# A change to a kernel

A Trainium2 kernel in raw Bass. Each change is traced through the code before it is run; then its result is given, and at the end why.

## The inputs

From the reference program:

~~~python
D_MODEL = 1024
BATCH = 1
SEQ = 256
DEPTH = 4
CHUNK = 64
N_MIXERS = 3
HEAD_DIM = 64
N_HEADS = D_MODEL // HEAD_DIM
D_FF = -(-8 * D_MODEL // (3 * 256)) * 256
RMS_EPS = 1e-6
ROPE_THETA = 10000.0
RW_DECAY_LORA = max(32, int(round(1.8 * D_MODEL ** 0.5 / 32)) * 32)
RW_AAA_LORA = max(32, int(round(1.8 * D_MODEL ** 0.5 / 32)) * 32)
RW_MV_LORA = max(32, int(round(1.3 * D_MODEL ** 0.5 / 32)) * 32)
RW_GATE_LORA = max(32, int(round(0.6 * D_MODEL ** 0.8 / 32)) * 32)
RW_GN_EPS = HEAD_DIM * 1e-5
SB_QBLOCK = 128
DS_TOPK_MAX = 256
DS_IDX_HEADS = 8
DS_IDX_DIM = 64
DS_QBLOCK = CHUNK
DS_IN_WIDTH = 3 * D_MODEL + DS_IDX_HEADS * DS_IDX_DIM + DS_IDX_DIM + DS_IDX_HEADS
N_RWKV = (DEPTH + 2) // 3
N_SB = (DEPTH + 1) // 3
N_DSA = DEPTH // 3
DEPTH_2 = 2
GRID_W = 64
CTX_LEN = 256
EPS = 1e-6
N_MOD = 9
D_FF_2 = 2816
CONV_A_W = 256
CONV_A_K = 3
SGU_W = 256
SGU_GROUPS = 4
SGU_GROUP_W = SGU_W // SGU_GROUPS
CHUNK_2 = 128
DA_HEADS = 4
DA_HEAD_DIM = 64
CONF_W = 256
def setup_inputs(seed=0):
    out = dict(first_inputs(seed))
    for name, value in second_inputs(seed + 1).items():
        if name != "x":
            out[name + "_2"] = value
    return out
def setup_inputs(seed=0):
    import zlib
    import numpy as np
    out = dict(_drawn_inputs(seed))
    spreads = {}
    factors = {'norm_mix': 3.098,
     'norm_ffn': 3.861,
     'rw_w1': 8.0,
     'rw_w2': 8.0,
     'rw_a0': 3.478,
     'rw_v0': 8.0,
     'rw_v1': 3.573,
     'rw_v2': 3.525,
     'rw_k_k': 5.325,
     'rw_k_a': 3.224,
     'rw_ln_w': 7.197,
     'rw_ln_b': 7.513,
     'ds_q_norm': 8.0,
     'ds_k_norm': 8.0,
     'norm_g_2': 4.588,
     'sgu_b_2': 56.1,
     'lam_p_2': 3.077,
     'subln_g_2': 200.0,
     'conf_db_2': 64.0,
     'conf_ln_g_2': 200.0,
     'conf_ln_b_2': 200.0,
     'final_g_2': 23.686}
    for name, (base, spread) in spreads.items():
        noise = np.random.default_rng([zlib.crc32(name.encode()), seed]).standard_normal(out[name].shape)
        drawn = base * np.exp(spread * noise) if base else spread * noise
        out[name] = jnp.asarray(drawn.astype(out[name].dtype))
    for name, factor in factors.items():
        out[name] = (out[name] * factor).astype(out[name].dtype)
    return out
~~~

## The kernel

This version passes the check below. Parts that the changes do not touch are left out, as marked.

~~~python
from contextlib import ExitStack, contextmanager
import numpy as np
import concourse.bass as bass
import concourse.mybir as mybir
F32 = mybir.dt.float32
F32R = mybir.dt.float32r
ACT = mybir.ActivationFunctionType
ALU = mybir.AluOpType
AX_X = mybir.AxisListType.X
P = 128
S = 256
TT = S // P
D = 1024
C = D // P
H = 16
DH = 64
# ... lines 17 to 19 left out
CHUNK = 64
NCH = S // CHUNK
L_W, L_A, L_G, L_V = 64, 64, 160, 32
# ... lines 23 to 57 left out
    def after(self, eng, sem, n=1):
        have = self.at(eng, sem) + n
        self.start(eng, sem, have)
        if (sem, name_of(eng)) in self.turns:
            i, per = self.turns[sem, name_of(eng)]
            assert have > 0
            return i * per + have
        return have if have > 0 else None
# ... lines 66 to 72 left out
        for sem, k in per.items():
# ... lines 74 to 93 left out
    return Projection(name, C, [(w, 0, 0, 1, 0, operand)], by_chunk=True)
def pair(name, w_a, col_a, kc_a, w_b, col_b, kc_b, n_out, operand_a, operand_b):
    return Projection(name, n_out // P, [(w_a, col_a, 0, kc_a, 0, operand_a), (w_b, col_b, 0, kc_b, 1, operand_b)])
def constants():
# ... lines 98 to 101 left out
    parts["ident"] = p == f
    parts["headones"] = p // DH == f // DH
    half = DH // 2
    rot = np.zeros((P, P))
    for m in range(P):
        if m % DH < half:
            rot[m + half, m] = -1.0
        else:
            rot[m - half, m] = 1.0
# ... lines 111 to 119 left out
    inv = (1.0 / (np.float32(10000.0) ** (np.arange(half, dtype=np.float32) / np.float32(half)))).astype(np.float32)
    ang = (np.arange(S, dtype=np.float32)[None, :] * inv[np.arange(P) % half][:, None]).astype(np.float32)
# ... lines 122 to 129 left out
    j, i = np.arange(P)[:, None] % CHUNK, np.arange(CHUNK)[None, :]
# ... lines 131 to 137 left out
    parts["carry"] = np.broadcast_to(t % CHUNK != 0, (P, S))
    at, cols, n = {}, [], 0
    for name, a in parts.items():
        a = np.asarray(a, np.float32)
        at[name] = (n, a.shape[1])
        cols.append(a)
        n += a.shape[1]
    return np.ascontiguousarray(np.concatenate(cols, axis=1)), at
# ... lines 146 to 162 left out
def build(nc, a, out, CONST_AT):
# ... lines 164 to 168 left out
    ADA_FIRST = ADA_GROUPS - 4 * NCH
    ADA_SETS = 3
    with ExitStack() as ctx:
        place = [-(-nc.sbuf_base // 64) * 64]
        def sb(name, cols, dt=F32, at=None):
            off = place[0] if at is None else at
            t = nc.alloc_sbuf_tensor_at(name, [P, cols], dt, offset=off)
            if at is None:
                place[0] += -(-cols * 4 // 64) * 64
            return t
        def sem(name):
            return ctx.enter_context(nc.semaphore(name))
        def v3(t, n=S):
            return t[:, :].rearrange("p (c t) -> p c t", t=n)
# ... lines 183 to 189 left out
        CTX = sb("CTX", C * S)
# ... lines 191 to 206 left out
        W = []
# ... lines 208 to 219 left out
        VF = sb("VF", C * S)
        l_at = place[0]
        lw1, la1, lg1, lv1 = sb("lw1", C * L_W), sb("la1", C * L_A), sb("lg1", C * L_G), sb("lv1", C * L_V)
        lwa2 = sb("lwa2", D)
        lg2 = sb("lg2", D)
        lgv2 = sb("lgv2", D)
        BRH, BRL = sb("BRH", 10 * S, F32R, at=l_at), sb("BRL", 10 * S, F32R, at=l_at + 10 * S * 4)
        assert place[0] <= nc.sbuf_usable_end, (place[0], nc.sbuf_usable_end)
        bank = [ctx.enter_context(nc.psum_tensor(f"bank{i}", [P, 512], F32)) for i in range(8)]
        def const(name):
            o, n = CONST_AT[name]
            return cst[:, o:o + n]
        VEC_v, VEC2_v = v3(VEC, AW)[:, :, AW - NV:AW], v3(VEC2, NV2)
# ... lines 233 to 237 left out
        after, repeat = counts.after, counts.repeat
        const_landed = sem("const_landed")
        rows_landed = sem("rows_landed")
        x_rows_landed = sem("x_rows_landed")
        rows2_landed = sem("rows2_landed")
        const_rest_landed = sem("const_rest_landed")
        diag_ready = sem("diag_ready")
        rstd_ready = sem("rstd_ready")
        h_copied = sem("h_copied")
        centre_made = sem("centre_made")
        centred = sem("centred")
        centred_taken = sem("centred_taken")
        centre_squares = sem("centre_squares")
        spread_ready = sem("spread_ready")
        bonus_gated = sem("bonus_gated")
        gate_scaled = sem("gate_scaled")
        y_gated = sem("y_gated")
        keys_ready = sem("keys_ready")
        blend_ready = sem("blend_ready")
        bonus_ready = sem("bonus_ready")
        mixed_ready = sem("mixed_ready")
        lora_landed = sem("lora_landed")
# ... lines 260 to 280 left out
        dve_step = sem("dve_step")
        act_step = sem("act_step")
        out_landed = sem("out_landed")
        head_in = sem("head_in")
# ... lines 285 to 313 left out
        y_taken = sem("y_taken")
# ... lines 315 to 368 left out
        AH_v, AL_v = v3(AH, AW), v3(AL)
        A = (AH_v[:, :, 0:S], AL_v)
        A_SHIFTED = (AH_v[:, :, 0:S + 2], AL_v)
        OUT = (v3(OUTH), v3(OUTL))
        HID = (v3(HH), v3(HL))
        BR = (v3(BRH), v3(BRL))
# ... lines 375 to 386 left out
        for layer in range(DEPTH):
# ... lines 388 to 393 left out
            elif layer % 3 == 1:
# ... lines 395 to 462 left out
        def load_panel(sp, g, s, slot, k=0):
# ... lines 464 to 521 left out
        def act_round(act, g, q):
            slot, n = (g.p0 + q) % RING, g.panels[q % g.pps][3] * g.width
            act.wait_ge(raw_landed[slot], after(act, raw_landed[slot], 16))
            act.activation(whi[slot][:, 0:n], raw[slot][:, 0:n], ACT.Copy).then_inc(hi_ready, 1)
# ... lines 526 to 623 left out
        def act_high_parts(act, name, until):
            f = FFN[name]
            for c in range(high_made[0], until):
# ... lines 627 to 631 left out
                if f.gain is None:
                    dst, made = (SQLAST[:, :], last_square) if c == C - 1 else (SQUARE, hi_part)
                    act.activation(dst, xc, ACT.Square).then_inc(made, 1)
# ... lines 635 to 638 left out
                act.activation(AH_v[:, c, 0:S], xc, ACT.Copy, scale=f.gain(c)).then_inc(hi_part, 1)
                if c == C - 1:
                    act.activation(SQLAST[:, :], xc, ACT.Square).then_inc(last_square, 1)
# ... lines 642 to 680 left out
        def act_squares(act, x, until):
            for c in range(squared[0], until):
                o = slice(c * S, (c + 1) * S)
                act.activation(W[8][:, o], x[:, o], ACT.Square).then_inc(squares_ready, 1)
# ... lines 685 to 790 left out
        def act_norm(act, x, h=None, shift=None):
# ... lines 792 to 797 left out
            for c in range(C):
# ... lines 799 to 802 left out
                else:
                    act.activation(o, i, ACT.Copy).then_inc(hi_part, 1)
# ... lines 805 to 809 left out
        def dve_norm(dve, x, gain, h, shift=None, to_operand=True):
# ... lines 811 to 822 left out
            for c in range(C):
                o = slice(c * S, (c + 1) * S)
# ... lines 825 to 944 left out
        def pe_heads(pe, mat, src, chunks=C, first=4, ready=head_in):
# ... lines 946 to 951 left out
        def dve_heads(dve, take, chunks=C, first=4):
            for c in range(0, chunks, 2):
                dve.wait_ge(head_sums, after(dve, head_sums))
                n = min(2, chunks - c) * S
                op = take(slice(c * S, c * S + n), bank[first + c // 2][:, 0:n])
# ... lines 957 to 964 left out
        RW_H, RW_D, RW_XA, RW_XB, RW_R, RW_K, RW_A, RW_CUM, RW_G = W[0], W[1], W[2], CTX, W[3], W[4], W[6], W[7], W[8]
        RW_T, KEPT = W[8], LAM
        RW_Q, RW_P, RW_B, RW_Y, RW_BONUS = W[3], W[0], W[1], W[4], W[2]
        lora_wa, lora_g, lora_gv = silu[0], silu[1], hid
        WEND = sb("WEND", C * NCH)
# ... lines 970 to 972 left out
        BC = sb("BC", 2 * C * S, at=w_at[6])[:, :].rearrange("p (c n s t) -> p c n s t", n=NCH, s=2, t=CHUNK)
# ... lines 974 to 976 left out
        PAST = const("past")
        KK_MIN = 1e-24
        HALF = [slice(h * Q4 // 2, (h + 1) * Q4 // 2) for h in range(2)]
        INV_BANKS = [(bank[0], bank[3], bank[2]), (bank[1], bank[6], bank[4])]
        GRAM_BANKS = [(bank[3], bank[2]), (bank[6], bank[4])]
        OUT_BANKS, STATE_BANKS = (bank[5], bank[4]), (bank[2], bank[6])
        ADA_BANK = bank[7]
# ... lines 984 to 996 stand in the diff
                parts.append(("v", RW_XA, lv1, L_V))
            return parts + [("g", RW_XB, lg1, L_G)]
        def sp_lora(sp, j):
            for t, w, n in ((lw1, "rw_w1", L_W), (la1, "rw_a1", L_A), (lg1, "rw_g1", L_G)):
                sp.dma_start(t[:, :].rearrange("p (c m) -> p c m", m=n),
# ... lines 1002 to 1013 stand in the diff
        def pe_lora_in(pe, part, first=False):
            name, x, w1, n = part
# ... lines 1016 to 1030 stand in the diff
            return bank[1:4] if name == "g" else bank[4:8]
        def pe_lora_out(pe, part, act_known=False):
            name = part[0]
            banks = lora_banks(name)
            if not act_known:
                pe.wait_ge(lora_act, after(pe, lora_act))
            for t in range(C):
                if t >= len(banks):
                    pe.wait_ge(lora_taken, after(pe, lora_taken))
                o, cols = banks[t % len(banks)][:, 0:S], slice(t * P, (t + 1) * P)
                if name == "w":
                    mm = pe.matmul(o, lwa2[0:64, cols], lora_wa[0:64, :], start=True, stop=True)
# ... lines 1043 to 1052 stand in the diff
            act_lora_out(act, part, j)
        def act_lora_mid(act, part):
            name = part[0]
            act.wait_ge(lora_mid, after(act, lora_mid))
            if name == "w":
                op = act.activation(lora_wa[0:64, :], bank[4][0:64, 0:S], ACT.Tanh)
# ... lines 1059 to 1068 stand in the diff
            dst = {"w": RW_CUM, "a": RW_A, "v": RW_XA, "g": RW_G}[name]
            banks = lora_banks(name)
            for t in range(C):
                act.wait_ge(lora_out, after(act, lora_out))
                o, i = dst[:, t * S:(t + 1) * S], banks[t % len(banks)][:, 0:S]
                if name == "g":
                    op = act.activation(o, i, ACT.Copy)
                else:
                    b = vec("rw_v0", 0, t) if name == "v" else vec(f"rw_{name}0", j, t)
                    op = act.activation(o, i, ACT.Sigmoid, bias=b)
# ... lines 1079 to 1085 left out
        def act_entry(act, layer):
# ... lines 1087 to 1092 left out
            def high(c):
                act.wait_ge(mixed_ready, after(act, mixed_ready))
                act.activation(AH_v[:, c, 0:S], rw_mixed(c), ACT.Copy).then_inc(hi_part, 1)
            for c in range(C):
# ... lines 1097 to 1099 left out
                act.activation(RW_H[:, c * S:(c + 1) * S], rw_h(c), ACT.Copy).then_inc(h_copied, 1)
# ... lines 1101 to 1165 left out
        def act_rwkv(act, layer):
# ... lines 1167 to 1178 left out
            for c in range(C):
                cs, scale = slice(c * S, (c + 1) * S), vec("rw_k_k", j, c)
                act.activation(RW_P[:, cs], RW_K[:, cs], ACT.Copy, scale=scale)
                op = act.activation(RW_B[:, cs], RW_K[:, cs], ACT.Square, scale=scale)
# ... lines 1183 to 1188 left out
            for c in range(C):
                cs = slice(c * S, (c + 1) * S)
# ... lines 1191 to 1206 left out
            for ch in range(NCH):
                act.wait_ge(turned_ready, after(act, turned_ready))
                act.activation(VS[0][DH:P, :], bank[1][DH:P, :], ACT.Copy)
                act.activation(VS[1][0:DH, :], bank[1][0:DH, :], ACT.Copy).then_inc(turned_taken, 1)
                if ch < NCH - 1:
                    act.wait_ge(turned_ready, after(act, turned_ready))
                    act.activation(TBC[0], bank[1][:, :], ACT.Copy)
                    act.activation(TBC[1], bank[0][:, :], ACT.Copy).then_inc(turned_taken, 1)
                for lv in range(1, 6):
                    for h, banks in zip(HALF, INV_BANKS):
# ... lines 1217 to 1220 left out
                        act.activation(o, i, ACT.Copy).then_inc(inv_half_taken, 1)
                    if lv == 2:
                        act.wait_ge(rhs_ready, after(act, rhs_ready))
                        act.activation(RHS, bank[5][:, :], ACT.Copy).then_inc(rhs_taken, 1)
                    if ch == 1 and lv < 5:
                        if lv == 1:
                            act.wait_ge(bonus_gated, after(act, bonus_gated))
                        for c in (2 * lv - 2, 2 * lv - 1):
                            cs = slice(c * S, (c + 1) * S)
                            op = act.activation(RW_G[:, cs], RW_G[:, cs], ACT.Copy, scale=vec("rw_ln_w", layer // 3, c))
                        if lv == 4:
                            op.then_inc(gate_scaled, 1)
                for h, banks in zip(HALF, INV_BANKS):
                    act.wait_ge(sol_ready, after(act, sol_ready))
                    for s, r in enumerate((slice(0, DH), slice(DH, P))):
                        act.activation(VS[s][r, h], banks[0][r, h], ACT.Copy, scale=-1.0).then_inc(sol_taken, 1)
# ... lines 1237 to 1260 stand in the diff
                act.activation(SPREAD[p][:, :], SPREAD[p][:, :], ACT.Ln, bias=eps[:, 2:3], scale=1.0 / DH).then_inc(act_step, 1)
            for p in range(4):
                act.wait_ge(act_step, after(act, act_step))
                act.activation(SPREAD[p][:, :], SPREAD[p][:, :], ACT.Exp, scale=-0.5).then_inc(root_ready, 1)
            for p in range(4):
                act.wait_ge(y_gated, after(act, y_gated))
                act.activation(OUTH[:, pairs[p]], SPREAD[p][:, :], ACT.Copy).then_inc(hi_part, 1)
            act_round(act, out_panels, 3)
            act_panels(act, f"rw{layer}.out")
        def pe_ada_half(pe, rnd, half, ps):
            for j in range(RING):
# ... lines 1272 to 1274 left out
                if half == 0:
                    pe.wait_ge(landed, after(pe, landed, 16))
                c = quarter * (ADA_ROWS // P) + half
                mm = pe.matmul(ps[32 * row:32 * row + 32, :], cond[:, 32 * c:32 * c + 32], data[:, half * ADA_N:(half + 1) * ADA_N],
                               start=c == 0, stop=c == C - 1)
                if half == ADA_ROWS // P - 1:
                    mm.then_inc(direct_used, 1)
        def pe_ada_turn(pe, ps, groups):
            n = 32 * groups
            pe.wait_ge(ada_rows, after(pe, ada_rows))
            for k in range(ADA_N // P):
                mm = pe.transpose(ps[:, k * P:k * P + n], ada_tok[0:n, k * P:(k + 1) * P], const("ident")[0:n, 0:n])
            mm.then_inc(ada_turned, 1)
        def act_ada_rows(act, ps, groups):
            act.wait_ge(direct_used, after(act, direct_used, RING * groups))
            act.activation(ada_tok[0:32 * groups, :], ps[0:32 * groups, :], ACT.Copy).then_inc(ada_rows, 1)
        def act_ada_place(act, l, ps, first, groups):
# ... lines 1292 to 1294 left out
            for g in range(groups):
                op = act.activation(o[:, g], ps[:, :].rearrange("p (k m) -> p k m", k=k)[:, :, 32 * g:32 * g + 2], ACT.Copy)
            op.then_inc(ada_ready, 1)
        def pe_ada_start(pe, layer):
# ... lines 1299 to 1301 left out
            def ada_round(rnd):
                for half in range(2):
                    pe_ada_half(pe, rnd, half, bank[0])
# ... lines 1305 to 1307 left out
        def pe_scan(pe, layer):
            V = rw_values(layer)
            halves = [[(c, slice(DH * hh, DH * hh + DH)) for c in range(C // 2 * h, C // 2 * (h + 1)) for hh in range(2)]
# ... lines 1311 to 1313 left out
            SIDES = (slice(0, DH), slice(DH, 2 * DH))
            def other(r):
                return SIDES[1 - r.start // DH]
            def fill():
                ch, v = visits[0] // VISITS, visits[0] % VISITS
                visits[0] += 1
                if v in ADA_VISITS:
                    if ch and v == 0:
                        pe.wait_ge(ada_ready, after(pe, ada_ready))
                    n = ADA_VISITS.index(v)
                    pe_ada_half(pe, ADA_FIRST + RING * ch + n // 2, n % 2, ADA_BANK)
# ... lines 1325 to 1330 stand in the diff
                    return t[r, c * S + ch * CHUNK:c * S + (ch + 1) * CHUNK]
                def sq(t, c, r):
                    return t[r, c * DH:(c + 1) * DH]
                last = ch == NCH - 1
# ... lines 1335 to 1338 left out
                def crossed(o, stat, mov, c):
                    for r, x in zip(SIDES, SIDES[::-1]):
                        mm = pe.matmul(sq(o, c, x), stat(c, r), mov(c, r), start=True, stop=True)
                    return mm
                def of(t):
# ... lines 1344 to 1356 stand in the diff
                    if ch:
                        pe.wait_ge(state_ready, after(pe, state_ready))
                    if ch and h:
                        pe.wait_ge(y_taken, after(pe, y_taken, 2))
# ... lines 1361 to 1364 left out
                if ch:
                    for c, r in heads:
                        mm = pe.matmul(sq(bank[5], c, r), tok(RW_P, c, r), sq(STATE, c, r), start=c == 0, stop=False)
# ... lines 1368 to 1370 left out
                if not last:
                    for c, r in heads:
                        mm = pe.matmul(bank[1 - SIDES.index(r)][:, c * DH:(c + 1) * DH], keys(c, r), eye(c, r), start=True, stop=True)
                    mm.then_inc(turned_ready, 1)
                fill()
                for lv in range(1, 6):
# ... lines 1377 to 1399 left out
                    if lv == 2:
                        if ch:
                            pe.wait_ge(side_done, after(pe, side_done))
                        for c, r in heads:
                            x, s = other(r), SIDES.index(r)
                            mm = pe.matmul(sq(bank[5], c, r), GPQ[s][x, c, 0, :], sq(VS[s], c, x), start=not ch and c == 0, stop=c == C - 1)
# ... lines 1406 to 1414 left out
                if ch:
                    for h in range(2):
                        for c, r in halves[h]:
                            mm = pe.matmul(sq(OUT_BANKS[h], c, r), sq(STATE, c, r), tok(RW_Q, c, r), start=c in firsts, stop=False)
                        mm.then_inc(side_done, 1)
                for h in range(2):
                    fill()
                    if ch:
                        pe.wait_ge(side_done, after(pe, side_done))
                    pe.wait_ge(sol_taken, after(pe, sol_taken, 2))
                    for c, r in halves[h]:
                        s = SIDES.index(r)
                        mm = pe.matmul(sq(OUT_BANKS[h], c, r), VS[s][:, c * DH:(c + 1) * DH], GPQ[s][:, c, 1, :],
                                       start=not ch and c in firsts, stop=c in lasts)
# ... lines 1429 to 1435 left out
            assert visits[0] == NCH * VISITS
            pe.wait_ge(ada_ready, after(pe, ada_ready))
        def pe_rwkv(pe, layer):
# ... lines 1439 to 1442 left out
            pe.wait_ge(lora_landed, after(pe, lora_landed, 16 * (9 if layer else 7)))
# ... lines 1444 to 1457 left out
            pe_heads(pe, const("headones"), RW_B, ready=keys_ready)
            for s in range(2, 6):
                tile(s)
            pe_heads(pe, const("headones"), RW_B)
# ... lines 1462 to 1464 left out
            for rnd in range(ADA_FIRST):
                ada_round(rnd)
            pe_lora_out(pe, parts[-1], act_known=True)
            pe_ada_turn(pe, bank[0], ADA_FIRST)
# ... lines 1469 to 1489 stand in the diff
                tile(s)
        def dve_scan(dve, layer):
            def masked(dst, src, mask):
                return dve.tensor_tensor(dst.rearrange("p (c t) -> p c t", t=DH), src.rearrange("p (c t) -> p c t", t=DH),
                                         const(mask).unsqueeze(1).to_broadcast([P, dst.shape[1] // DH, DH]), ALU.mult)
            def eye_minus(t):
                v = t.rearrange("p (c t) -> p c t", t=DH)
                return dve.scalar_tensor_tensor(v, v, -1.0, const("eye64").unsqueeze(1).to_broadcast([P, C, DH]),
                                                ALU.mult, ALU.add)
            wend = WEND[:, :].rearrange("p (c n) -> p c n", n=NCH)
            for ch in range(NCH):
# ... lines 1501 to 1505 left out
                for h in range(2):
                    dve.wait_ge(gram_ready, after(dve, gram_ready))
                    for s, r in enumerate((slice(0, DH), slice(DH, P))):
                        g = GRAM_BANKS[h][s][r, :].rearrange("p (c k t) -> p c k t", k=2, t=DH)[:, :, 0, :]
                        y = IY[r, HALF[h]].rearrange("p (c t) -> p c t", t=DH)
                        op = dve.tensor_tensor(y, g, const("upper0")[r, :].unsqueeze(1).to_broadcast([DH, C // 2, DH]), ALU.mult)
# ... lines 1512 to 1523 left out
                for lv in range(1, 6):
# ... lines 1525 to 1534 left out
                    if ch == 0 and lv < 5:
                        if lv == 1:
                            dve.wait_ge(lora_taken, after(dve, lora_taken, 8))
                        for c in (2 * lv - 2, 2 * lv - 1):
                            cs = slice(c * S, (c + 1) * S)
                            op = dve.scalar_tensor_tensor(RW_BONUS[:, cs], RW_BONUS[:, cs], vec("rw_ln_b", layer // 3, c),
                                                          RW_G[:, cs], ALU.add, ALU.mult)
# ... lines 1542 to 1550 stand in the diff
                    if ch == NCH - 1:
                        continue
                    src = STATE_BANKS[k][:, h]
                    if ch:
                        dve.tensor_tensor(STATE[:, h], STATE[:, h], src, ALU.add).then_inc(dve_step, 1)
                        dve.wait_ge(dve_step, after(dve, dve_step))
                        src = STATE[:, h]
                    dve.tensor_tensor(STATE[:, h].rearrange("p (c t) -> p c t", t=DH), src.rearrange("p (c t) -> p c t", t=DH),
                                      wend[:, cs, ch:ch + 1].to_broadcast([P, C // 2, DH]), ALU.mult).then_inc(state_ready, 1)
                    dve.wait_ge(state_ready, after(dve, state_ready))
            dve.wait_ge(head_in, after(dve, head_in, 2))
        def dve_rwkv(dve, layer):
            j = layer // 3
            V = rw_values(layer)
            dve_entry(dve, layer)
            def mixed(k, dst):
                for c in range(C):
                    cs = slice(c * S, (c + 1) * S)
# ... lines 1569 to 1596 left out
            kk, b, t = RW_P, RW_B, RW_T
            def blended_value(s, j, banks):
                o, first, ps = V[:, s * S:(s + 1) * S], VF[:, s * S:(s + 1) * S], banks[0][:, 0:S]
# ... lines 1600 to 1604 left out
            tile = dve_tiles(dve, f"rw{layer}.v", blended_value if layer else take_copy(dve, V), by_hand=True)
# ... lines 1606 to 1609 left out
            for c in range(C):
                cs = slice(c * S, (c + 1) * S)
                op = dve.tensor_tensor_scan(RW_CUM[:, cs], const("carry"), RW_CUM[:, cs], 0.0, ALU.mult, ALU.add)
# ... lines 1613 to 1620 left out
            for c in range(C):
                cs = slice(c * S, (c + 1) * S)
                op = dve.scalar_tensor_tensor(b[:, cs], RW_R[:, cs], vec("rw_r_k", j, c), RW_K[:, cs], ALU.mult, ALU.mult)
            op.then_inc(head_in, 1)
            dve.wait_ge(head_in, after(dve, head_in))
# ... lines 1626 to 1638 left out
            dve_heads(dve, lambda s, ps: dve.tensor_tensor(RW_BONUS[:, s], ps, V[:, s], ALU.mult)).then_inc(bonus_ready, 1)
# ... lines 1640 to 1642 left out
            g64 = [x[:, :].rearrange("p (g t) -> p g t", t=CHUNK) for x in (kk, RW_CUM)]
            dve.tensor_tensor(g64[0][:, :, 1:CHUNK], g64[0][:, :, 1:CHUNK], g64[1][:, :, 0:CHUNK - 1], ALU.mult)
            dve.tensor_copy(WEND[:, :].unsqueeze(2), g64[1][:, :, CHUNK - 1:CHUNK])
            dve.tensor_tensor(RW_Q[:, :], RW_R[:, :], RW_CUM[:, :], ALU.mult).then_inc(dve_step, 1)
            dve.wait_ge(dve_step, after(dve, dve_step))
            for s, r in enumerate((slice(0, DH), slice(DH, P))):
                for side, t in ((s, b), (1 - s, RW_K)):
                    grown, t = (x[r, :].rearrange("p (c n t) -> p c n t", n=NCH, t=CHUNK) for x in (RW_XB, t))
# ... lines 1651 to 1664 stand in the diff
            for p in range(4):
                dve.wait_ge(root_ready, after(dve, root_ready))
                dve.tensor_tensor(SPREAD[p][:, :], SPREAD[p][:, :], yc[:, pairs[p]], ALU.mult).then_inc(dve_step, 1)
                dve.wait_ge(dve_step, after(dve, dve_step))
                dve.tensor_tensor(SPREAD[p][:, :], SPREAD[p][:, :], RW_BONUS[:, pairs[p]], ALU.add).then_inc(y_gated, 1)
# ... lines 1670 to 1686 left out
        def head_rows(hd):
            return slice(DH * (hd % 2), DH * (hd % 2) + DH), hd // 2
        def pe_sb(pe):
# ... lines 1690 to 1700 left out
            def later(hd):
                pe.wait_ge(later_in, after(pe, later_in))
                m, o = SB_MASKED[hd % 4], bank[6 + hd % 2]
                for st in range(TT):
                    for qt in range(st, TT):
                        for kt in range(st, qt + 1):
                            at = [SB_AT[x] + (qt - x) * P for x in (st, kt)]
                            mm = pe.matmul(o[:, at[0]:at[0] + P], const("after") if kt == st else ones[:, :],
# ... lines 1709 to 1722 left out
            pairs = [(hd, hd + 1) for hd in range(0, H, 2)]
            tile = pe_panels(pe, "sb.v", fills=0, by_hand=True)
            for st in range(G["sb.v"].steps):
                tile(st)
                if st == 1:
                    pe.wait_ge(bank_free, tiles_of("sb.k"))
                    for hd in pairs[0]:
                        scores(hd)
            for g, pair_ in enumerate(pairs):
# ... lines 1732 to 1735 left out
                if g + 1 < len(pairs):
                    for hd in pairs[g + 1]:
# ... lines 1738 to 1740 left out
                if g:
                    for hd in pair_:
                        later(hd)
                    for hd in pairs[g - 1]:
                        output(hd)
            for hd in pairs[-1]:
# ... lines 1747 to 1750 left out
        def act_sb(act):
# ... lines 1752 to 1754 left out
            pairs = [(hd, hd + 1) for hd in range(0, H, 2)]
# ... lines 1756 to 1766 left out
            for st in range(G["sb.v"].steps):
                tile(st)
                if st == 1:
                    softplus(pairs[0])
            for g, pair_ in enumerate(pairs):
                if g + 1 < len(pairs):
                    softplus(pairs[g + 1])
# ... lines 1774 to 1779 left out
        def dve_sb(dve, layer):
# ... lines 1781 to 1783 left out
            def masked(hd):
# ... lines 1785 to 1789 left out
                dve.tensor_tensor(SB_MASKED[b], SB_SP[b], const("earlier"), ALU.mult).then_inc(later_in, 1)
# ... lines 1791 to 1797 left out
            def weights(hd):
                dve.wait_ge(att_raw, after(dve, att_raw))
                o = SB_LOG[hd % 8]
                dve.tensor_tensor(o, o, const("earlier"), ALU.mult).then_inc(att_ready, 1)
            def store(pair_):
                dve.wait_ge(heads_out, after(dve, heads_out))
                c = pair_[0] // 2
                cs = slice(c * S, (c + 1) * S)
# ... lines 1806 to 1810 left out
            pairs = [(hd, hd + 1) for hd in range(0, H, 2)]
            tile = dve_tiles(dve, "sb.v", take_tokens(dve, VT_[:, :].rearrange("p (a m) -> p a m", m=D)), by_hand=True)
            for st in range(G["sb.v"].steps):
                tile(st)
                if st == 1:
                    for hd in pairs[0]:
                        masked(hd)
            for g, pair_ in enumerate(pairs):
                for hd in pair_:
                    logits(hd)
                if g + 1 < len(pairs):
                    for hd in pairs[g + 1]:
# ... lines 1823 to 1854 left out
        def pe_ds(pe):
# ... lines 1856 to 1876 left out
            def square_sums(squares):
                pe.wait_ge(head_in, after(pe, head_in))
# ... lines 1879 to 1884 left out
            for st in range(C):
# ... lines 1886 to 1888 left out
                if st == 2:
                    pe.wait_ge(head_in, after(pe, head_in))
# ... lines 1891 to 1909 left out
            for st in range(G["ds.v"].steps):
# ... lines 1911 to 1915 left out
                if st == 2:
                    pe.wait_ge(head_in, after(pe, head_in))
# ... lines 1918 to 1920 left out
            def turn(hd):
# ... lines 1922 to 1946 left out
        def act_ds(act):
            act_norm(act, X, W[0])
            act_panels(act, "ds.qi")
            def squares_of(n):
                g = G[f"ds.{n}"]
                def square(st, j, k):
                    act.activation(DS_SQ[n][:, st * S:(st + 1) * S], bank[(g.t0 + j * g.tiles) % RING][:, 0:S],
                                   ACT.Square).then_inc(ds_squared, 1)
# ... lines 1955 to 1994 left out
            def turned(hd):
# ... lines 1996 to 1998 left out
                act.activation(DS_PT[hd % 2], bank[6 + hd % 2][:, :], ACT.Copy).then_inc(att_turned_taken, 1)
# ... lines 2000 to 2005 left out
        def dve_ds(dve, layer):
# ... lines 2007 to 2019 left out
            def rotated(t, chunks=C):
                dve_heads(dve, lambda c, ps: dve.tensor_tensor(t[:, c], ps, t[:, c], ALU.add), chunks).then_inc(head_in, 1)
                dve.wait_ge(head_in, after(dve, head_in))
            def normed(t):
# ... lines 2024 to 2027 left out
                op.then_inc(head_in, 1)
                dve.wait_ge(head_in, after(dve, head_in))
# ... lines 2030 to 2058 left out
            def selected():
                dve.tensor_tensor(SC2, SC2, SC, ALU.is_equal).then_inc(dve_step, 1)
                dve.wait_ge(dve_step, after(dve, dve_step))
                dve.tensor_scalar(SEL, SC2, HIDE, None, ALU.mult).then_inc(head_in, 1)
                dve.wait_ge(head_in, after(dve, head_in))
# ... lines 2064 to 2073 left out
            dve.memset(SC, 0.0).then_inc(head_in, 1)
            dve.wait_ge(head_in, after(dve, head_in))
# ... lines 2076 to 2173 left out
        def sp_setup(sp):
            sp.dma_start(cst[:, 0:IDENT], a["const"][:, 0:IDENT]).then_inc(const_landed, 16)
# ... lines 2176 to 2188 left out
        def sp_const_rest(sp):
            sp.dma_start(cst[:, IDENT:], a["const"][:, IDENT:]).then_inc(const_rest_landed, 16)
# ... lines 2191 to 2210 left out
        def pe_small_tables(pe):
# ... lines 2212 to 2214 left out
            pe.transpose(bank[5][:, 2 * NV2:2 * NV2 + 12], ROWS3[0:12, :], const("ident")[0:12, 0:12]).then_inc(vec_turned, 1)
# ... lines 2216 to 2234 left out
                op = dve.tensor_scalar(STD[:, tt * P:(tt + 1) * P], const("ident"), X_INV[:, tt:tt + 1], None, ALU.mult)
# ... lines 2236 to 2254 left out
        def pe_turn_out(pe, src):
            pe.wait_ge(turn_in, after(pe, turn_in))
            for k in range(4):
                tt, half = k // 2, k % 2
# ... lines 2259 to 2286 left out
        def pe_lambda(pe):
            pe.wait_ge(lam_in, after(pe, lam_in))
            pe.matmul(bank[6][:, 0:2], const("headones"), LAM[:, 2:4], start=True, stop=True).then_inc(lam_sums, 1)
# ... lines 2290 to 2299 left out
        def dve_modulation(dve, l):
            dve.wait_ge(ada_ready, (1 + NCH) * (l + 1))
# ... lines 2302 to 2326 left out
        for layer in range(DEPTH):
# ... lines 2328 to 2356 left out
        def pe_ffn_turning(pe, name, turn=None):
# ... lines 2358 to 2373 left out
        def dve_ffn_turning(dve, name, l, turn=None):
# ... lines 2375 to 2412 left out
        def pe_total(pe, src, ps, chunks=2):
            pe.wait_ge(head_in, after(pe, head_in))
# ... lines 2415 to 2417 left out
        def dve_layer_norm(dve, t, ps):
            def centre():
# ... lines 2420 to 2425 left out
                dve.tensor_tensor(LN_SQ, t, t, ALU.mult).then_inc(head_in, 1)
                dve.wait_ge(head_in, after(dve, head_in))
# ... lines 2428 to 2442 left out
        def pe_diff(pe, s):
# ... lines 2444 to 2455 left out
            def turn(u):
# ... lines 2457 to 2472 left out
        def act_diff(act, s):
# ... lines 2474 to 2483 left out
            def copied(u):
# ... lines 2485 to 2487 left out
                act.activation(DAT[u % 2][:, 0:nk], bank[6][:, 0:nk], ACT.Copy).then_inc(da_copied, 1)
# ... lines 2489 to 2531 left out
        def pe_mix(pe, l, s):
# ... lines 2533 to 2544 left out
            def turn_v():
                pe.wait_ge(head_in, after(pe, head_in))
# ... lines 2547 to 2572 left out
            scores, turn, output = pe_diff(pe, s)
# ... lines 2574 to 2601 left out
        def act_mix(act, l, s):
# ... lines 2603 to 2610 left out
            act.activation(t, t, ACT.Sigmoid).then_inc(glu_ready, 1)
# ... lines 2612 to 2626 left out
            def copy_weights():
                act.wait_ge(sgu_turned, after(act, sgu_turned))
                act.activation(SGWT, bank[5][:, :], ACT.Copy).then_inc(sgu_copied, 1)
            def copy_v():
                act.wait_ge(sgu_turned, after(act, sgu_turned))
                act.activation(V_TOK, bank[6][:, :], ACT.Copy).then_inc(sgu_copied, 1)
# ... lines 2633 to 2647 left out
            for n, b in enumerate(MERGE_ORDER[0:3]):
                tile = gated(b, by_hand=True)
                for st in range(C):
# ... lines 2651 to 2660 left out
                    if i == last:
                        act.wait_ge(da_stored, after(act, da_stored, NU))
                        act.activation(W[6][:, 0:4 * S], DO, ACT.Square).then_inc(da_squared, 1)
# ... lines 2664 to 2678 left out
        def take_angles(dve, dst, sine):
            def take(st, j, banks):
                ps, cs = banks[0][:, 0:S], slice(st * S, (st + 1) * S)
                dve.tensor_tensor(sine[:, cs], ps, const("sin_axial"), ALU.mult)
                dve.tensor_tensor(dst[:, cs], ps, const("cos_axial"), ALU.mult).then_inc(bank_free, 1)
            return take
        def dve_mix(dve, l, s):
# ... lines 2686 to 2746 left out
            def signalled():
                dve.memset(da_top[:, 0:1], 0.0).then_inc(head_in, 1)
                dve.wait_ge(head_in, after(dve, head_in))
# ... lines 2750 to 2771 left out
            def normed():
                divide().then_inc(head_in, 1)
                dve.wait_ge(head_in, after(dve, head_in))
# ... lines 2775 to 3038 left out
~~~

## The check

Each version is built for the chip and then run in the instruction-level simulator with its race detector on. The run must end, and the outputs must be finite and agree with the reference within bounds. A version can fail by a data race, a semaphore race, a deadlock, NaN or inf, wrong values, a read of memory that it has not written, or a refusal by the build. The simulator fills memory that was never written with NaN and refuses most reads of bytes that still belong to an earlier tile.

## Change 1, to the kernel above

~~~diff
--- before.py
+++ after.py
@@ -984,13 +984,15 @@
         VISITS = 1 + 5 * 4 + 4 + 1
         ADA_VISITS = (0, 4, 8, 12, 15, 18, 20, 23)
         CENTRE = sb("CENTRE", P, at=a_at)
-        CENTRED, SPREAD = bank[0:4], bank[4:8]
+        SPREAD = bank[4:8]
         FIRST_TILES = 3
         cond = sb("cond", C * 32)
         ada_tok = sb("ada_tok", ADA_N, at=a_at + C * AW * 4)
         both = [sb(f"both{l}", N_MOD * C * 2) for l in range(D2)]
         def rw_values(layer):
             return VF if layer == 0 else W[5]
+        def y_squares(layer):
+            return W[5] if layer == 0 else VF
         def lora_parts(layer):
             parts = [("w", RW_XB, lw1, L_W), ("a", RW_XB, la1, L_A)]
             if layer:
@@ -1002,12 +1004,12 @@
                                             a[w][j].rearrange("(c p) m -> p c m", p=P)).then_inc(lora_landed, 16)
             sp.dma_start(lwa2[0:64, :], a["rw_w2"][j]).then_inc(lora_landed, 16)
             sp.dma_start(lwa2[64:128, :], a["rw_a2"][j]).then_inc(lora_landed, 16)
-            sp.dma_start(lg2[:, :], a["rw_g2"][j][0:P, :]).then_inc(lora_landed, 16)
-            sp.dma_start(lgv2[0:32, :], a["rw_g2"][j][P:L_G, :]).then_inc(lora_landed, 16)
+            sp.dma_start(lg2[0:L_G // 2, :], a["rw_g2"][j][0:L_G // 2, :]).then_inc(lora_landed, 16)
+            sp.dma_start(lgv2[0:L_G // 2, :], a["rw_g2"][j][L_G // 2:L_G, :]).then_inc(lora_landed, 16)
             if j:
                 sp.dma_start(lv1[:, :].rearrange("p (c m) -> p c m", m=L_V),
                                             a["rw_v1"][j - 1].rearrange("(c p) m -> p c m", p=P)).then_inc(lora_landed, 16)
-                sp.dma_start(lgv2[32:64, :], a["rw_v2"][j - 1]).then_inc(lora_landed, 16)
+                sp.dma_start(lg2[96:P, :], a["rw_v2"][j - 1]).then_inc(lora_landed, 16)
         def pe_lora(pe, part, first=False):
             pe_lora_in(pe, part, first)
             pe_lora_out(pe, part)
@@ -1016,15 +1018,15 @@
             pe.wait_ge(lora_in, after(pe, lora_in))
             if not first:
                 pe.wait_ge(lora_taken, after(pe, lora_taken, 4))
-            base = {"w": 0, "a": 64, "v": 32, "g": 0}[name]
-            m = min(n, P)
+            base = {"w": 0, "a": 64, "v": 96, "g": 0}[name]
+            m = n if n <= P else n // 2
             w3 = w1[:, :].rearrange("p (c m) -> p c m", m=n)
             for c in range(C):
                 mm = pe.matmul(bank[4][base:base + m, 0:S], w3[:, c, 0:m], x[:, c * S:(c + 1) * S],
                                start=c == 0, stop=c == C - 1)
             if n > P:
                 for c in range(C):
-                    mm = pe.matmul(bank[5][0:n - P, 0:S], w3[:, c, P:n], x[:, c * S:(c + 1) * S],
+                    mm = pe.matmul(bank[5][0:n - m, 0:S], w3[:, c, m:n], x[:, c * S:(c + 1) * S],
                                    start=c == 0, stop=c == C - 1)
             mm.then_inc(lora_mid, 1)
         def lora_banks(name):
@@ -1043,10 +1045,11 @@
                 elif name == "a":
                     mm = pe.matmul(o, lwa2[64:128, cols], lora_wa[64:128, :], start=True, stop=True)
                 elif name == "v":
-                    mm = pe.matmul(o, lgv2[32:64, cols], lora_gv[32:64, :], start=True, stop=True)
+                    mm = pe.matmul(o, lg2[96:P, cols], lora_gv[96:P, :], start=True, stop=True)
                 else:
-                    pe.matmul(o, lg2[:, cols], lora_g[:, :], start=True, stop=False)
-                    mm = pe.matmul(o, lgv2[0:32, cols], lora_gv[0:32, :], start=False, stop=True)
+                    half = slice(0, L_G // 2)
+                    pe.matmul(o, lg2[half, cols], lora_g[half, :], start=True, stop=False)
+                    mm = pe.matmul(o, lgv2[half, cols], lora_gv[half, :], start=False, stop=True)
                 mm.then_inc(lora_out, 1)
         def act_lora(act, part, j):
             act_lora_mid(act, part)
@@ -1059,10 +1062,11 @@
             elif name == "a":
                 op = act.activation(lora_wa[64:128, :], bank[4][64:128, 0:S], ACT.Copy)
             elif name == "v":
-                op = act.activation(lora_gv[32:64, :], bank[4][32:64, 0:S], ACT.Copy)
+                op = act.activation(lora_gv[96:P, :], bank[4][96:P, 0:S], ACT.Copy)
             else:
-                act.activation(lora_g[:, :], bank[4][:, 0:S], ACT.Sigmoid)
-                op = act.activation(lora_gv[0:32, :], bank[5][0:32, 0:S], ACT.Sigmoid)
+                half = slice(0, L_G // 2)
+                act.activation(lora_g[half, :], bank[4][half, 0:S], ACT.Sigmoid)
+                op = act.activation(lora_gv[half, :], bank[5][half, 0:S], ACT.Sigmoid)
             op.then_inc(lora_act, 1)
         def act_lora_out(act, part, j):
             name = part[0]
@@ -1237,24 +1241,23 @@
                 act_ada_rows(act, ADA_BANK, 4)
                 for k, h in enumerate(HALF):
                     act.wait_ge(chunk_out, after(act, chunk_out))
-                    act.activation(v3(RW_Y)[:, k * C // 2:(k + 1) * C // 2, ch * CHUNK:(ch + 1) * CHUNK],
-                                   OUT_BANKS[k][:, h].rearrange("p (c t) -> p c t", t=CHUNK),
-                                   ACT.Copy).then_inc(y_taken if ch < NCH - 1 else head_in, 1)
+                    o = OUT_BANKS[k][:, h].rearrange("p (c t) -> p c t", t=CHUNK)
+                    square, y = (v3(t)[:, k * C // 2:(k + 1) * C // 2, ch * CHUNK:(ch + 1) * CHUNK]
+                                 for t in (y_squares(layer), RW_Y))
+                    if ch == NCH - 1:
+                        act.activation(square, o, ACT.Square).then_inc(centre_squares, 1)
+                        act.activation(y, o, ACT.Copy).then_inc(head_in, 1)
+                    else:
+                        act.activation(y, o, ACT.Copy)
+                        act.activation(square, o, ACT.Square).then_inc(y_taken, 1)
                 act_ada_place(act, layer // 3, ADA_BANK, ADA_FIRST + 4 * ch, 4)
             out_panels = G[f"rw{layer}.out"]
             pairs = [slice(2 * p * S, 2 * (p + 1) * S) for p in range(4)]
-            def squared_pair(p):
-                act.wait_ge(centred, after(act, centred))
-                act.activation(RW_B[:, pairs[p]], CENTRED[p][:, :], ACT.Square).then_inc(centre_squares, 1)
             for slot in range(RING):
                 counts.start(act, raw_landed[slot], 16 * out_panels.p0 // RING)
             act_round(act, out_panels, 0)
             act.activation(log_probe[:, :], eps[:, 2:3], ACT.Ln)
-            squared_pair(0)
-            squared_pair(1)
             act_round(act, out_panels, 1)
-            squared_pair(2)
-            squared_pair(3)
             act_round(act, out_panels, 2)
             for p in range(4):
                 act.wait_ge(spread_ready, after(act, spread_ready))
@@ -1325,6 +1328,7 @@
                 elif v == VISITS - 1:
                     pe_ada_turn(pe, ADA_BANK, 4)
             pe.wait_ge(scan_in, after(pe, scan_in))
+            pe.wait_ge(centre_made, after(pe, centre_made))
             pe.wait_ge(ada_ready, after(pe, ada_ready))
             for ch in range(NCH):
                 def tok(t, c, r):
@@ -1344,13 +1348,15 @@
                     return lambda c, r: tok(t, c, r)
                 def eye(c, r):
                     return const("ident")[r, r]
+                def centred(c, r):
+                    return CENTRE[r, r]
                 def keys(c, r):
                     return BC[r, c, ch].rearrange("p s t -> p (s t)")
                 def queries(c, r):
                     return PQ[r, :, c * S + ch * CHUNK:c * S + (ch + 1) * CHUNK]
                 for c in range(C):
                     mm = straight(bank[0], of(RW_P), lambda c, r: BC[r, c, ch, SIDES.index(r), :], c)
-                    turn = crossed(bank[1], of(V), eye, c)
+                    turn = crossed(bank[1], of(V), centred, c)
                 mm.then_inc(gram_ready, 1)
                 turn.then_inc(turned_ready, 1)
                 for h in range(2):
@@ -1469,21 +1475,14 @@
             pe.wait_ge(lora_taken, after(pe, lora_taken, 3))
             pe.wait_ge(bonus_ready, after(pe, bonus_ready))
             pe_scan(pe, layer)
-            pe.wait_ge(centre_made, after(pe, centre_made))
+            pe.wait_ge(y_taken, after(pe, y_taken, 2))
             for p in range(4):
                 if p % 2 == 0:
-                    pe.wait_ge(head_in, after(pe, head_in))
+                    pe.wait_ge(centre_squares, after(pe, centre_squares))
                 for c in range(2):
                     cs = slice((2 * p + c) * S, (2 * p + c + 1) * S)
-                    mm = pe.matmul(CENTRED[p][:, c * S:(c + 1) * S], CENTRE[:, :], RW_Y[:, cs], start=True, stop=True)
-                mm.then_inc(centred, 1)
-            for p in range(4):
-                pe.wait_ge(centre_squares, after(pe, centre_squares))
-                for c in range(2):
-                    cs = slice((2 * p + c) * S, (2 * p + c + 1) * S)
-                    mm = pe.matmul(SPREAD[p][:, c * S:(c + 1) * S], const("headones"), RW_B[:, cs], start=True, stop=True)
+                    mm = pe.matmul(SPREAD[p][:, c * S:(c + 1) * S], const("headones"), y_squares(layer)[:, cs], start=True, stop=True)
                 mm.then_inc(spread_ready, 1)
-            pe.wait_ge(centred_taken, after(pe, centred_taken, 4))
             pe_first_tiles(pe, f"rw{layer}.out", FIRST_TILES)
             tile = pe_panels(pe, f"rw{layer}.out", by_hand=True, chunked=True)
             for s in range(FIRST_TILES, C):
@@ -1542,9 +1541,6 @@
                         if lv == 4:
                             op.then_inc(bonus_gated, 1)
                             dve.wait_ge(bonus_gated, after(dve, bonus_gated))
-                    elif ch == 0:
-                        dve.scalar_tensor_tensor(CENTRE[:, :], const("headones"), -1.0 / DH, const("ident"),
-                                                 ALU.mult, ALU.add).then_inc(centre_made, 1)
                 for k, h in enumerate(HALF):
                     dve.wait_ge(chunk_out, after(dve, chunk_out))
                     cs = slice(k * C // 2, (k + 1) * C // 2)
@@ -1651,14 +1647,16 @@
                     op = dve.tensor_tensor(BC[r, :, :, side, :], t, grown, ALU.mult)
             op.then_inc(scan_in, 1)
             dve.wait_ge(scan_in, after(dve, scan_in))
+            dve.scalar_tensor_tensor(CENTRE[:, :], const("headones"), -1.0 / DH, const("ident"),
+                                     ALU.mult, ALU.add).then_inc(centre_made, 1)
             dve_scan(dve, layer)
-            yc = RW_P
+            yc = W[1]
             pairs = [slice(2 * p * S, 2 * (p + 1) * S) for p in range(4)]
             dve.wait_ge(gate_scaled, after(dve, gate_scaled))
             for p in range(4):
-                dve.wait_ge(centre_squares, after(dve, centre_squares))
-                dve.tensor_tensor(yc[:, pairs[p]], CENTRED[p][:, :], RW_G[:, pairs[p]], ALU.mult).then_inc(centred_taken, 1)
-            dve.wait_ge(centred_taken, after(dve, centred_taken, 4))
+                op = dve.tensor_tensor(yc[:, pairs[p]], RW_Y[:, pairs[p]], RW_G[:, pairs[p]], ALU.mult)
+            op.then_inc(dve_step, 1)
+            dve.wait_ge(dve_step, after(dve, dve_step))
             def low(p):
                 dve.wait_ge(hi_part, after(dve, hi_part))
                 dve.tensor_tensor(OUTL[:, pairs[p]], SPREAD[p][:, :], OUTH[:, pairs[p]], ALU.subtract).then_inc(operand_ready, 2)
~~~

### Trace

1. The diff in order.
   - `CENTRED` (banks 0-3) goes. `SPREAD = bank[4:8]` stays.
   - `y_squares(layer)` is new: `W[5]` in layer 0, `VF` in layer 3.
   - `sp_lora`: gate weights split 80 + 80 rows into `lg2[0:80]` and `lgv2[0:80]`; value weights move to `lg2[96:P]`.
   - `pe_lora_in`, `pe_lora_out`, `act_lora_mid`: matching slices, "v" at partition 96, "g" as 80 + 80.
   - `act_rwkv`: each chunk gives a Square and a Copy from `OUT_BANKS`; semaphores `y_taken`, `centre_squares`, `head_in`. `squared_pair` goes, and the wait on `centred` with it.
   - `pe_scan`: waits for `centre_made`; the value turn multiplies by `CENTRE[r, r]`.
   - `pe_rwkv`: the centring matmuls go, and with them waits on `head_in` (two) and `centred_taken`. A wait `y_taken` +2 arrives; `centre_squares` is waited at p = 0 and p = 2.
   - `dve_scan`, `dve_rwkv`: `CENTRE` is made before the scan; `yc = W[1]`, read from `RW_Y`; the waits on `centre_squares` and `centred_taken` go.

2. Lora weights. L_G = 160, so `L_G // 2` = 80: rows 0-79 and 80-159, all of `rw_g2`. Value weights take 32 rows at 96-127 of `lg2`. Rows 80-95 are never written, and `lg2[half, cols]` and `lg2[96:P, cols]` never read them. The DMA count stays 7, plus 2 if `j`, matching `16 * (9 if layer else 7)`. This closes.

3. Lora matmuls. For "g", n = 160 > 128, so m = 80: bank 4 gets `w3[:, c, 0:80]`, bank 5 gets `w3[:, c, 80:160]`, 80 rows. For "v", m = 32 and the output is bank 4 at 96:128. Both operands of the second "v" matmul start at 96, and the Trainium skill's tensor-engine page lists 0/32/64/96 as tile positions. ACT writes `lora_gv[96:P, :]` before `lora_act`, which PE waits on. No mismatch is found.

4. Does centring V give the centred output? The turn computes V^T (tokens x dims) times `CENTRE[r, r]`, which is I - 1/64 on a 64x64 block. The triangular solve and state products act on tokens and keys, leaving the value dimension as a free index, so the subtraction of the head mean carries through. The bonus uses uncentred `V[:, s]`, as it did. The arithmetic closes.

5. `CENTRE` lifetime. DVE writes it after `scan_in` and increments `centre_made` once per rwkv layer; PE waits once in `pe_scan` before chunk 0. It lies at `a_at`, over AH. The V tiles that read AH must be complete before DVE forms `RW_BONUS` from V, which precedes this write. The old write fell in chunk 0 at lv 5 with the contents needed after the scan, so chunks 1-3 already had to leave those bytes alone. This closes as far as printed.

6. Squares destination. In layer 0, V is `VF` and squares go to `W[5]`; in layer 3, V is `W[5]` and squares go to `VF`. The blend's `VF` reads by DVE precede `scan_in`, which precedes `chunk_out`, which ACT waits on. Any scratch in lines left out that serves both layers while V is live would have to avoid both buffers, since each holds V once. No fault is found.

7. Banks of the spread. `OUT_BANKS` = (bank 5, bank 4). In the last chunk ACT reads bank 5 twice, then bank 4 twice:
   - `act.activation(square, o, ACT.Square).then_inc(centre_squares, 1)`
   - `act.activation(y, o, ACT.Copy).then_inc(head_in, 1)`

   PE's p = 0 writes `SPREAD[0]` = bank 4 after only one `centre_squares`. Could that meet ACT's reads of bank 4? Something before p = 0 must order both Copies ahead; the sole candidate is the new wait `pe.wait_ge(y_taken, after(pe, y_taken, 2))`. Its count has to be formed.

8. Increments of `y_taken`, NCH = 4. The printed code raises it only in the `else` branch, once per k:
   - ch 0: 1, 2
   - ch 1: 3, 4
   - ch 2: 5, 6
   - ch 3: takes the `if ch == NCH - 1` branch, which raises `centre_squares` and `head_in`, not `y_taken`.

   The total for layer 0 is 6.

9. PE's waits on `y_taken`. In the scan: `if ch and h: pe.wait_ge(y_taken, after(pe, y_taken, 2))`.
   - ch 0: none
   - ch 1, h = 1: 2
   - ch 2, h = 1: 4
   - ch 3, h = 1: 6

   `after` computes `have = self.at(eng, sem) + n` and records it, so the scan leaves PE at 6. The added wait asks for 8. Might `turns` reduce it? That branch returns `i * per + have`, which for a non-negative turn is no smaller than `have`. The semaphore stands at 6.

10. Can anything raise it later? ACT's next `y_taken` increments are in layer 3's scan. After its last chunk in layer 0, ACT does a few panel rounds and then waits on `spread_ready`, which PE raises only after the blocked wait. DVE passes `dve_scan` through `head_in` +2, forms `yc`, and waits for `root_ready`, which ACT raises after `spread_ready`. PE, ACT and DVE are all stopped in layer 0.

11. The `head_in` count. Before, PE consumed ACT's two `head_in` increments at p = 0 and p = 2; DVE still consumes them at the end of `dve_scan`. PE now consumes none, so its own count would lag by 2. `square_sums` in `pe_ds` uses `pe.wait_ge(head_in, after(pe, head_in))` and would then be satisfied early, a race in a later layer. That place lies beyond the wait of step 9 and is not reached.

12. Remaining places. `yc = W[1]`: DVE writes it after both last `head_in` increments, which follow PE's last `chunk_out`, so the scan's PE reads are behind it. `RW_Y` was written by ACT before the same increments, and `op.then_inc(dve_step, 1)` with its wait covers DVE's reuse. `centre_squares` gets 2 increments and PE waits 2; DVE no longer waits on it.

13. Weighing. Certain on every schedule and met first is the wait for `y_taken` >= 8 in layer 0, where six increments exist. PE stops before the spread matmuls, with ACT and DVE behind it. The lagging `head_in` count ranks second because it cannot be reached. The forecast is a hang.

Verdict before the run: it deadlocks (chance of passing: 3 in 100).

### Result

The version deadlocked.

~~~text
DeadlockException: Deadlock detected!
simulate(): machine quiescent with 22 timeline(s) still parked — deadlock:
  core 0 I-13273: parked on SemWait { wait: SyncWait { sync_type: semaphore, id: 185, ant_name: Some("y_taken"), wait_mode: sem_ge_imm, wait_value: Some(8), wait_reg: None }, receive_overhead_ns: 12 }
  core 0 I-34448: parked on SemWait { wait: SyncWait { sync_type: semaphore, id: 158, ant_name: Some("root_ready"), wait_mode: sem_ge_imm, wait_value: Some(2), wait_reg: None }, receive_overhead_ns: 7 }
  core 0 I-4045: parked on SemWait { wait: SyncWait { sync_type: semaphore, id: 133, ant_name: Some("hi_ready"), wait_mode: sem_ge_reg, wait_value: None, wait_reg: Some("Pool_tmp_4042") }, receive_overhead_ns: 35 }
  core 0 I-447: parked on SemWait { wait: SyncWait { sync_type: semaphore, id: 134, ant_name: Some("lo_ready"), wait_mode: sem_ge_imm, wait_value: Some(28), wait_reg: None }, receive_overhead_ns: 0 }
  core 0 I-6245: parked on SemWait { wait: SyncWait { sync_type: semaphore, id: 112, ant_name: Some("spread_ready"), wait_mode: sem_ge_imm, wait_value: Some(1), wait_reg: None }, receive_overhead_ns: 8 }
[cut]
~~~

## Trying a fix

Steps 8 to 10 found it: I-13273 is PE's added wait for `y_taken` >= 8, while six increments exist. I-6245 (`spread_ready` >= 1) and I-34448 (`root_ready` >= 2) wait behind it. The repair must order both last Copies before the spread and restore step 11's `head_in` count.

~~~diff
--- before.py
+++ after.py
@@ -1476,5 +1476,5 @@
             pe.wait_ge(bonus_ready, after(pe, bonus_ready))
             pe_scan(pe, layer)
-            pe.wait_ge(y_taken, after(pe, y_taken, 2))
+            pe.wait_ge(head_in, after(pe, head_in, 2))
             for p in range(4):
                 if p % 2 == 0:
~~~

ACT raises `head_in` once after each last Copy, so PE's wait for two puts all reads of banks 5 and 4 before the spread. PE again consumes two `head_in` increments per rwkv layer, as before the change, and `y_taken` stays level at six per layer. The remaining risk is a fault hidden behind the hang, such as an alias of `W[5]`, `VF` or `W[1]` in lines left out. A pass is more likely. Chance of passing: 84 in 100.

The patched version passed the check.

The run confirms that the hang is gone with the centring edits kept; the patched version was not run on a chip. The patch cures the fault: the awaited increments are made. The first spread matmul writes bank 4 and needs the second Copy. "PE again consumes two `head_in` increments per rwkv layer" counts only the closing pair: `pe_heads(pe, const("headones"), RW_B)` takes another by its default `ready=head_in`. The restored count was not tested alone.

## Why change 1 failed

The deciding rule, from the code, is that a wait passes only if its count can be reached by increments that do not themselves depend on that wait passing; they may still be made while the engine waits. Before the change, PE took the order after the last chunk from `head_in`, which ACT raises there, and its waits on `y_taken` stopped with the scan, level with the increments. A chip would hang too, since its engines wait on the same semaphore values.

The trace in hindsight. The forecast of a hang was right. Steps 8 and 9 decided it, and the parked waits agree with step 10. Step 7 is false in "the sole candidate is the new wait". `pe_scan` ends with `pe.wait_ge(ada_ready, after(pe, ada_ready))`, and ACT issues the last chunk's `act_ada_place` after both Copies, so that wait is another candidate; whether it suffices alone was not run. Step 11's lagging `head_in` count is a second fault by the code, but no run showed it; the patched version makes PE wait for both increments again, before p = 0. Step 5 rests partly on left-out lines for the readers of AH. The hang left the values of steps 2 to 6 and their layer 3 part untested; the patched version keeps those edits and passed, which tests them together and not one by one.

To carry over. When a wait is added after a loop whose last trip signals different semaphores, total the increments from the branches and compare them with the cumulative count that the helper asks for. When a wait is removed, check that the same engine's later counts on that semaphore still match.
